# A change to a kernel

A Trainium2 kernel in Tile. Each change is traced through the code before it is run; then its result is given, and at the end why.

## The inputs

From the reference program:

~~~python
D_MODEL = 2048
BATCH = 1
SEQ = 256
DEPTH = 1
DEC_BATCH = 8
DEC_SEQ = 1
PAST_LEN = 2048
PAGE_SIZE = 128
D_MIX = D_MODEL
D_A = D_MIX // 2
D_B = D_MIX - D_A
H_A = 4
DK = D_A // H_A
DV = D_A // H_A
G_B = 8
CONV_W = 3
D_FF = 5504
CHUNK = 64
GATE_CAP = 15.0
EPS = 1e-6
D_IN_TOT = 4 * D_A + 2 * H_A + 3 * D_B
kernel_name = "hymba_mlstm_shortconv_macaron_step"
_drawn_inputs = setup_inputs
def setup_inputs(seed: int = 0) -> dict:
    key = jax.random.key(seed)
    ks = iter(jax.random.split(key, 32))
    f32 = jnp.float32
    def nrm(shape, scale):
        return jax.random.normal(next(ks), shape, f32) * scale
    def gain(shape):
        return 1.0 + nrm(shape, 0.05)
    b_in = jax.random.normal(next(ks), (DEPTH, H_A), f32) * 0.1
    b_fg = 3.0 + jax.random.normal(next(ks), (DEPTH, H_A), f32) * 0.1
    return {
        "x_prompt": nrm((BATCH, SEQ, D_MODEL), 1.0),
        "x_sample": nrm((DEC_BATCH, DEC_SEQ, D_MODEL), 1.0),
        "state_mlstm_C": nrm((DEPTH, DEC_BATCH, H_A, DK, DV), 0.1),
        "state_mlstm_n": nrm((DEPTH, DEC_BATCH, H_A, DK), 0.1),
        "state_mlstm_m": nrm((DEPTH, DEC_BATCH, H_A), 1.0),
        "state_conv": nrm((DEPTH, DEC_BATCH, CONV_W - 1, D_B), 1.0),
        "norm_ffn1": gain((DEPTH, D_MODEL)),
        "ffn1_gate": nrm((DEPTH, D_MODEL, D_FF), D_MODEL ** -0.5),
        "ffn1_up": nrm((DEPTH, D_MODEL, D_FF), D_MODEL ** -0.5),
        "ffn1_down": nrm((DEPTH, D_FF, D_MODEL), D_FF ** -0.5),
        "norm_mix": gain((DEPTH, D_MODEL)),
        "w_in": nrm((DEPTH, D_MODEL, D_IN_TOT), D_MODEL ** -0.5),
        "b_gates": jnp.concatenate([b_in, b_fg], axis=-1),
        "conv_w": nrm((DEPTH, CONV_W, D_B), CONV_W ** -0.5),
        "conv_b": nrm((DEPTH, D_B), 0.02),
        "norm_mlstm": gain((DEPTH, D_A)),
        "norm_conv": gain((DEPTH, D_B)),
        "w_out": nrm((DEPTH, D_MIX, D_MODEL), D_MIX ** -0.5),
        "norm_ffn2": gain((DEPTH, D_MODEL)),
        "ffn2_gate": nrm((DEPTH, D_MODEL, D_FF), D_MODEL ** -0.5),
        "ffn2_up": nrm((DEPTH, D_MODEL, D_FF), D_MODEL ** -0.5),
        "ffn2_down": nrm((DEPTH, D_FF, D_MODEL), D_FF ** -0.5),
        "norm_final": gain((D_MODEL,)),
    }
def setup_inputs(seed=0):
    import zlib
    import numpy as np
    out = dict(_drawn_inputs(seed))
    spreads = {}
    factors = {'conv_b': 4.82, 'norm_mlstm': 3.775, 'norm_ffn2': 3.65}
    for name, (base, spread) in spreads.items():
        noise = np.random.default_rng([zlib.crc32(name.encode()), seed]).standard_normal(out[name].shape)
        drawn = base * np.exp(spread * noise) if base else spread * noise
        out[name] = __import__('jax').numpy.asarray(drawn.astype(out[name].dtype))
    for name, factor in factors.items():
        out[name] = (out[name] * factor).astype(out[name].dtype)
    return out
~~~

## The kernel

This version passes the check below. Parts that the changes do not touch are left out, as marked.

~~~python
from contextlib import ExitStack
import concourse.bass as bass
import concourse.tile as tile
from concourse import mybir
from concourse.masks import make_identity
from concourse._compat import with_exitstack
F32 = mybir.dt.float32
F32R = mybir.dt.float32r
F16 = mybir.dt.float16
AF = mybir.ActivationFunctionType
ALU = mybir.AluOpType
D = 2048
KB = D // 128
SEQ = 256
NS = 8
T = SEQ + NS
DFF = 5504
NFB = DFF // 128
# ... lines 19 to 24 left out
WK = 8
WARM = 29
SW, SX, S3 = 2.0**14, 2.0**8, 2.0**8
SA = {"1": 2.0**9, "2": 2.0**7}
SEEN = 16
# ... lines 30 to 32 left out
SPANS = [slice(128, T), slice(0, 128)]
# ... lines 34 to 36 left out
SEVEN = list(range(7, 22, 3)) + list(range(22, NFB, 3))
TH = T // 2
# ... lines 39 to 47 left out
MIX_ORDER = "h0 c0 h1 c1 c2 h2 c3 c4 h3 c5 c6 c7 o0 o1 o2 o3 o4 o5 o6 o7".split()
# ... lines 49 to 51 left out
def weight_plan(a, apart=()):
    plan = []
    def add(key, src, n, m=128):
        parts = -(-n // WK)
        cut = [n * i // parts for i in range(parts + 1)]
        for k0, k1 in zip(cut, cut[1:]):
            plan.append((key, src[:, k0:k1, :], k1 - k0, m, 1))
    def ffn(layer, first):
        gu, d = a[f"w{layer}gu"], a[f"w{layer}d"]
        for half, blocks in enumerate(HALVES):
            for j in blocks:
                if j >= first and j not in apart:
                    add((layer, "g", j), gu[j, 0], KB)
                    add((layer, "u", j), gu[j, 1], KB)
            for db in range(KB):
                b0, b1 = blocks[0], blocks[-1] + 1
                add((layer, "d", half, db), d[db][:, b0:b1, :], b1 - b0)
    four = a["w1gu"][0:2].rearrange("j g p k m -> p (j g) k m")
    for k0, nk, j0, nj in FIRST:
        plan.append(("four", four[:, j0 : j0 + nj, k0 : k0 + nk, :], nj * nk, 128, nj))
    ffn("1", 2)
    add("gates", a["wg"], KB, 64)
    for item in MIX_ORDER:
        for b in mix_blocks(item):
            add(("in", b), a["win"][b], KB)
    half = KB // 2
    for k0 in (0, half):
        for db in range(2):
            add(("out", db), a["wout"][db][:, k0 : k0 + half], half)
    for db in range(2, KB):
        add(("out", db), a["wout"][db], KB)
    ffn("2", 0)
    return plan
def hymba_step(tc: tile.TileContext, a: dict):
    nc = tc.nc
    with tc.tile_pool(name="shared", bufs=1) as pool:
# ... lines 88 to 96 left out
        with tc.If(again == 0, preferred_fallthrough_block=False, label="held") as held:
            pass
        with held.Else():
            step(tc, a, shared)
@with_exitstack
def step(ctx: ExitStack, tc: tile.TileContext, a: dict, shared, bad=None):
# ... lines 103 to 105 left out
    half_size = bad is not None
    PART = F16 if half_size else F32R
    sw, sx, s3 = (SW, SX, S3) if half_size else (1.0, 1.0, 1.0)
    sa = SA if half_size else {"1": 1.0, "2": 1.0}
    AHEAD = 5 if half_size else 2
    queue = nc.gpsimd if half_size else nc.sync
    side = nc.gpsimd if half_size else nc.vector
    const = ctx.enter_context(tc.tile_pool(name="const", bufs=1))
    hpool = ctx.enter_context(tc.tile_pool(name="hpool", bufs=1))
    xpool = ctx.enter_context(tc.tile_pool(name="xpool", bufs=1))
    wpool = ctx.enter_context(tc.tile_pool(name="wpool", bufs=3))
    tmp = ctx.enter_context(tc.tile_pool(name="tmp", bufs=2))
    psum = ctx.enter_context(tc.tile_pool(name="psum", bufs=4, space=PSUM))
# ... lines 119 to 121 left out
    for kb in range(0, KB, 2):
        t = hpool.tile([128, 2, T], F32, name=f"h{kb}", tag=f"h{kb}")
        hpair.append(t)
        h += [t[:, 0, :], t[:, 1, :]]
    bg = const.tile([64, 1], F32, name="bg")
    queue.dma_start(bg, a["bg"])
# ... lines 128 to 130 left out
    if half_size:
# ... lines 132 to 138 left out
    if half_size:
        for _ in range(WARM):
            idle = psum.tile([128, 512], F32, tag="ps", name="idle", bufs=8)
# ... lines 142 to 145 left out
    for n, g in ((D, 1.0 / (sw * sx)), (D, 1.0), (HD, 1.0), (128, 1.0)):
# ... lines 147 to 150 left out
    if half_size:
        gains = const.tile([128, V_FIN], F32, name="gains")
    if half_size:
# ... lines 154 to 159 left out
    plan = weight_plan(a, SEVEN if half_size else ())
    ready = []
    def high(dst, src, scale=1.0):
        if half_size or not isinstance(scale, float):
            nc.scalar.activation(dst, src, AF.Copy, scale=scale)
        else:
            nc.scalar.copy(dst, src)
    def low(dst, src, hi, scale=1.0):
        hi = hi if half_size else hi.bitcast(F32)
        if half_size or not isinstance(scale, float):
            nc.vector.scalar_tensor_tensor(
                dst, src, scale, hi, op0=ALU.mult, op1=ALU.subtract
            )
        else:
            nc.vector.tensor_tensor(dst, src, hi, op=ALU.subtract)
    def fetch():
        if not plan:
            return
        key, src, n, m, several = plan.pop(0)
        raw = wpool.tile([128, WK, 128], F32, tag="wraw", name="wraw", bufs=AHEAD + 1)[:, :n, :m]
        dst = raw.rearrange("p (f k) m -> p f k m", f=several) if several > 1 else raw
        nc.sync.dma_start(dst, src)
        hi = wpool.tile([128, WK, 128], PART, tag="whi", name="whi", bufs=AHEAD + 1)
        lo = wpool.tile([128, WK, 128], PART, tag="wlo", name="wlo", bufs=AHEAD + 1)
# ... lines 184 to 195 stand in the diff
    def tick(step=None):
        if step is None:
            seq[0] = int(seq[0]) + 1
        else:
            seq[0] += step
        for fn, args in agenda.pop(seq[0], []):
            fn(*args)
    def bank():
        return psum.tile([128, 512], F32, tag="ps", name="ps", bufs=8)
    def three(ps, wh, wl, xk, first, last):
        nc.tensor.matmul(ps, wh, xk[:, 0, :], start=first, stop=False)
        nc.tensor.matmul(ps, wh, xk[:, 1, :], start=False, stop=False)
        nc.tensor.matmul(ps, wl, xk[:, 0, :], start=False, stop=last)
    def product(key, x, order, m=128):
        tick()
# ... lines 211 to 217 stand in the diff
            for i in range(n):
                three(
                    ps, hi[:, i, :m], lo[:, i, :m], x[order[k]], k == 0, k == len(order) - 1
                )
# ... lines 222 to 288 stand in the diff
            return lambda k: forms[k][:, :, n]
        work = (
            (p, 1, lambda k: x[k][:, :, left]), (p, 0, lambda k: x[k + 8][:, :, left]),
            (r, 0, form(3)),
        )
        if c == 1:
            work = (
                (q, 0, lambda k: x[k][:, :, right]), (q, 2, form(1)), (q, 1, form(0)),
                (p, 2, form(2)),
            )
        for f, (ps, col, b) in enumerate(work):
            out = ps[:, col * TH : (col + 1) * TH]
            for k in range(8):
                for term, (w, part) in enumerate(((hi, 0), (hi, 1), (lo, 0))):
                    nc.tensor.matmul(
                        out, w[:, f, k, :], b(k)[:, part, :], start=(k + term == 0),
                        stop=(k == 7 and term == 2),
                    )
            if f == 1:
                tick(0.5)
    def product_beside(key, x):
# ... lines 310 to 316 stand in the diff
            for k in range(0, n, 4):
                for term, (w, part) in enumerate(((hi, 0), (hi, 1), (lo, 0))):
                    for c in range(4):
                        nc.tensor.matmul(
                            ps[32 * c : 32 * c + 32], w[:, k + c, :32],
                            x[k0 + k + c][:, part, :], start=(k0 + k + term == 0),
                            stop=(k0 + k + 4 == KB and term == 2), tile_position=(0, 32 * c),
                        )
            if k0 + n < KB:
                fetch()
        return ps
    def products2(keys, x, order):
        ps = [bank()[:, :T] for _ in keys]
        k = 0
# ... lines 331 to 337 stand in the diff
                for i in range(n):
                    three(
                        ps[j], hi[:, i, :], lo[:, i, :], x[order[k + i]], k + i == 0,
                        k + i == len(order) - 1,
                    )
                fetch()
                if j == 0:
                    tick(0.5)
            k += n
        return ps
    def products_by_span(keys, x, order, spans):
        if len(spans) == 1:
            for key in keys:
                yield key, spans[0], product(key, x, order)
            return
        held = {key: [] for key in keys}
        for _ in range(len(ready) + len(plan)):
            if not ready:
                fetch()
            tile_ = ready.pop(0)
            held[tile_[0]].append(tile_)
            fetch()
        for cols in spans:
            for key in keys:
# ... lines 362 to 364 left out
                for n_, (_, hi, lo, n) in enumerate(held[key]):
                    for i in range(n):
                        three(
                            ps, hi[:, i, :], lo[:, i, :], x[order[k]][:, :, cols], k == 0,
                            k == len(order) - 1,
# ... lines 370 to 373 left out
                yield key, cols, ps
    def products4(x, ahead):
        ps = [bank()[:, :T] for _ in range(4)]
        ahead(FIRST[0])
        fetch()
        for g, (k0, nk, j0, nj) in enumerate(FIRST):
# ... lines 380 to 382 left out
            else:
                while len(ready) < AHEAD + 1:
                    fetch()
            _, hi, lo, _ = ready.pop(0)
            for n, (w, part) in enumerate(((hi, 0), (hi, 1), (lo, 0))):
# ... lines 388 to 394 left out
    def t264(tag, bufs=2, p=128):
        return tmp.tile([p, T], F32, tag=tag, name=tag, bufs=bufs)
    def split(dst, src, scale):
        high(dst[:, 0, :], src, scale)
        low(dst[:, 1, :], src, dst[:, 0, :], scale)
    stat = squares = None
    stats, norms, verdicts = [], [], []
    if half_size:
# ... lines 403 to 405 left out
        twins = const.tile([128, 2, 2 * len(SEVEN)], F32, name="twins")
        twin = iter(range(2 * len(SEVEN)))
    def watch(ps, rows=None):
        if half_size:
            j, n = len(stats), ps.shape[-1]
            stats.append(j)
            for r in rows or [slice(0, 128)]:
                nc.vector.tensor_reduce(
                    stat[r, j : j + 1], ps[r, n - SEEN : n], axis=mybir.AxisListType.X,
                    op=ALU.add, apply_absolute_value=True,
                )
    def watch_norm(ssum):
        if half_size:
            j = 2 * len(norms)
            norms.append(j)
            for i, op in enumerate((ALU.min, ALU.add)):
                nc.vector.tensor_reduce(
                    squares[:, j + i : j + i + 1], ssum, axis=mybir.AxisListType.X, op=op
                )
    def judge_pairs(pairs):
        one, other = pairs[:, 0], pairs[:, 1]
        n = one.shape[-1]
        ok = tmp.tile([128, 3, n], F32, tag="okp", name="okp", bufs=1)
# ... lines 429 to 440 left out
        nc.vector.tensor_reduce(all_ok, ok, axis=mybir.AxisListType.XY, op=ALU.min)
        verdicts.append(all_ok)
    def judge(x, bounds):
        n = x.shape[-1]
        ok = tmp.tile([128, NSTAT], F32, tag="ok", name="ok", bufs=1)[:, :n]
# ... lines 446 to 450 left out
        nc.vector.tensor_reduce(all_ok, ok, axis=mybir.AxisListType.X, op=ALU.min)
        verdicts.append(all_ok)
    def rsqrt(out, ssum, n, g=1.0, later=False):
        s = rs[n, g]
        w = ssum.shape[-1]
        narrow = w <= NS
        def part(tag):
            if narrow:
                return tmp.tile([128, NS], F32, tag=tag + "8", name=tag + "8", bufs=2)
            return t264(tag, 1)
        y = part("rs_y")
        nc.scalar.activation(
            y[:, :w], ssum, AF.Abs_reciprocal_sqrt, bias=eps[n, g], scale=1.0 / (n * s * s)
        )
        def newton():
# ... lines 466 to 469 left out
            nc.vector.scalar_tensor_tensor(
                q[:, :w], ssum, n * EPS, q[:, :w], op0=ALU.add, op1=ALU.mult
            )
            nc.vector.scalar_tensor_tensor(
                out, q[:, :w], 3.0 * n * s * s, y[:, :w], op0=ALU.add, op1=ALU.mult
# ... lines 475 to 478 left out
    def column_sums(*src):
        ps = bank()[:, : src[0].shape[-1]]
        for i, s in enumerate(src):
            nc.tensor.matmul(ps, ones, s, start=(i == 0), stop=(i == len(src) - 1))
        return ps
    class Norm:
        def __init__(self, tag, col):
            self.tag, self.col, self.x, self.acc = tag, col, [None] * KB, None
            self.forms = []
        def block(self, kb):
            self.cut(kb)
            self.square(kb)
        def cut(self, kb):
            x = xpool.tile([128, 2, T], PART, tag=f"x{kb}", name=f"x{self.tag}{kb}")
            gain = gains[:, self.col + kb : self.col + kb + 1]
            if half_size and self.col == V_N1 and kb == 0:
                nc.vector.tensor_scalar(
                    x[:, 0, :], h[0], vecs[:, self.col : self.col + 1], sx, op0=ALU.mult,
                    op1=ALU.mult,
                )
                nc.vector.tensor_scalar_mul(gains, vecs[:, :V_FIN], sx)
                low(x[:, 1, :], h[0], x[:, 0, :], gain)
            else:
                split(x, h[kb], gain)
            self.x[kb] = x
            return x
        def form(self, k):
            b = tmp.tile([128, 4, TH], F32, tag="form_b", name="form_b", bufs=1)
            t = tmp.tile([128, 4, TH], F32, tag="form_t", name="form_t", bufs=1)
            for i, kb in enumerate((k + 8, k)):
                nc.scalar.activation(
                    b[:, 2 * i : 2 * i + 2].rearrange("p s t -> p (s t)"), h[kb], AF.Copy,
                    scale=gains[:, self.col + kb : self.col + kb + 1],
                )
            nc.vector.tensor_tensor(t[:, 0:2], b[:, 1:4:2], b[:, 0:2], op=ALU.subtract)
            nc.vector.tensor_tensor(t[:, 2], b[:, 3], t[:, 0], op=ALU.subtract)
            nc.vector.tensor_tensor(t[:, 3], t[:, 2], b[:, 2], op=ALU.subtract)
            x = self.fpool.tile([128, 2, 4, TH], PART, tag=f"f{k}", name=f"f{k}")
            high(x[:, 0], t)
            low(x[:, 1], t, x[:, 0])
            self.forms.append(x)
        def square(self, kb):
            new = self.acc is None
            sq = t264("acc", 1) if new else t264("sq")
            side.tensor_tensor(sq, h[kb], h[kb], op=ALU.mult)
            if new:
                self.acc = sq
            else:
                side.tensor_tensor(self.acc, self.acc, sq, op=ALU.add)
        def square_pairs(self, pool, pairs):
            for i in pairs:
                sq = pool.tile([128, 2, T], F32, tag=f"f{i}", name=f"sq{i}")
                nc.scalar.activation(sq, hpair[i], AF.Square)
                if i == 0:
                    self.acc = sq
                else:
                    nc.vector.tensor_tensor(self.acc, self.acc, sq, op=ALU.add)
                if i == KB // 2 - 1:
                    acc = t264("acc", 1)
                    nc.vector.tensor_tensor(acc, self.acc[:, 0], self.acc[:, 1], op=ALU.add)
                    self.acc = acc
        def finish_span(self, cols, *rest):
            self.ssum = column_sums(self.acc[:, cols], *rest)
            newton = rsqrt(self.r[:, cols], self.ssum, D, later=True)
            if half_size:
                j = len(stats)
                stats.append(j)
                nc.scalar.activation(
                    t264("ta")[:, : cols.stop - cols.start], self.ssum, AF.Copy, scale=2.0**10,
                    accum_out=stat[:, j : j + 1],
                )
            return newton
        def finish(self, *rest):
            self.r = t264("rstd", 1)
            self.ssum = column_sums(self.acc, *rest)
            rsqrt(self.r, self.ssum, D, 1.0 / (sw * sx))
            at(2, watch_norm, self.ssum)
    def ffn(layer, norm, done, start=None, end=None):
        with ExitStack() as stack:
            apool = stack.enter_context(tc.tile_pool(name=f"act_{norm.tag}", bufs=1))
            norm.fpool = fpool = stack.enter_context(
                tc.tile_pool(name=f"forms_{norm.tag}", bufs=1)
            )
            early = {}
            def gate_up(j, which):
                return early.pop((j, which), None) or product((layer, which, j), norm.x, range(KB))
            first = True
            seven = {}
# ... lines 567 to 599 stand in the diff
                for i, j in enumerate(blocks):
                    if half_size and j in SEVEN:
                        order += [("seven", i, j, 0)]
                    elif half_size and j - 2 in SEVEN:
                        order += [("seven", i - 2, j - 2, 1), ("one", i, j, 0)]
                    else:
                        order += [("one", i, j, 0)]
                for kind, i, j, c in order:
# ... lines 608 to 614 stand in the diff
                    if first and start is not None:
                        ps4 = start()
                        for n, ps in enumerate(ps4):
                            early[n // 2, "gu"[n % 2]] = ps
                        for step, pairs in ((0, (0, 1, 2)), (1, (3, 4)), (1.5, (5, 6)), (2, (7,))):
                            at(step, norm.square_pairs, fpool, pairs)
                        tick(0)
                        for which in "gu":
                            early[2, which] = product((layer, which, 2), norm.x, range(KB))
# ... lines 624 to 629 stand in the diff
                        first = False
                    zg = t264("ta")
                    nc.vector.tensor_tensor(zg, pg, norm.r, op=ALU.mult)
                    watch(pg)
                    sg = t264("tb")
                    nc.scalar.activation(sg, zg, AF.Silu)
                    pu = gate_up(j, "u")
                    zu = t264("tc")
                    nc.vector.tensor_tensor(zu, pu, norm.r, op=ALU.mult)
# ... lines 639 to 644 stand in the diff
                        h[db], ps, 0.5 / (sw * sa[layer]), h[db], op0=ALU.mult, op1=ALU.add
                    )
                    if half == 1:
                        done(db)
                    watch(ps)
# ... lines 650 to 655 stand in the diff
        if j0 == 0:
            if k0:
                nc.sync.dma_start(
                    hpair[k0 // 2][:, k0 % 2 : k0 % 2 + n, :], a["xt"][:, k0 : k0 + n, :]
                )
            for kb in range(k0, k0 + n):
                n1.cut(kb)
# ... lines 663 to 668 stand in the diff
        bank=bank, at=at, tick=tick, queue=queue, side=side,
        beyond=beyond, half_size=half_size,
        watch=watch, high=high, low=low, PART=PART, s3=s3,
        out_scale=1.0 / (sw * s3),
    ))
    nf = Norm("f", V_FIN)
    spans = SPANS if half_size else [slice(0, T)]
    nf.r = t264("rstd", 1)
    def gained(kb, cols):
        gain = vecs[:, V_FIN + kb : V_FIN + kb + 1]
        nc.scalar.activation(h[kb][:, cols], h[kb][:, cols], AF.Copy, scale=gain)
    def done(kb):
        nf.square(kb)
        gained(kb, slice(0, T))
    def scaled(i, cols, dma):
        t = hpair[i][:, :, cols]
        r = nf.r[:, cols].unsqueeze(1).to_broadcast([128, 2, cols.stop - cols.start])
# ... lines 686 to 688 left out
    def end(keys, act, order, scale):
        sums, late = [], []
        def early_span(cols, sums):
            nf.finish_span(cols, *sums)()
# ... lines 693 to 695 left out
            late.append(cols)
        for key, cols, ps in products_by_span(keys, act, order, spans):
            db = key[-1]
            t = h[db][:, cols]
            nc.vector.scalar_tensor_tensor(t, ps, scale, t, op0=ALU.mult, op1=ALU.add)
            sq = t264("sq")[:, : cols.stop - cols.start]
            nc.vector.tensor_tensor(sq, t, t, op=ALU.mult)
            sums.append(sq)
            if cols is spans[0]:
# ... lines 705 to 707 left out
            elif cols is not spans[-1]:
                at(1.5, early_span, cols, sums)
                sums = []
        newton = nf.finish_span(cols, *sums)
# ... lines 712 to 717 left out
    def judge_early():
        early.append(len(stats))
        judge(stat[:, : early[0]], SUMS)
        judge(squares, SQUARES)
        judge(twins.rearrange("p g n -> p (g n)"), SUMS)
        judge_pairs(twins)
    def judge_late():
        late = stat[:, early[0] : len(stats)]
        n = len(stats) - early[0]
        ok = tmp.tile([128, 2, n], F32, tag="ok", name="ok", bufs=1)
# ... lines 728 to 737 left out
    if half_size:
# ... lines 739 to 743 left out
    if half_size:
# ... lines 745 to 748 left out
        tc.mark_branch_hint_location("held", "LikelyTaken", engines=BRANCHING)
        tc.no_sync_barrier()
    for i in range(1 + half_size, NP):
        scaled(i, cols, queues[i])
def mix(tc, a, nm, n2, h, e):
    nc = tc.nc
    const, tmp, psum, vecs, zeros, ones = (
        e["const"], e["tmp"], e["psum"], e["vecs"], e["zeros"], e["ones"])
    ident, bg = e["ident"], e["bg"]
    product, split, rsqrt, column_sums, t264 = (
        e["product"], e["split"], e["rsqrt"], e["column_sums"], e["t264"])
    bank, at, tick, queue, side = e["bank"], e["at"], e["tick"], e["queue"], e["side"]
    watch, high, low, PART = e["watch"], e["high"], e["low"], e["PART"]
    all_k = range(KB)
    def project(b, out=None, tag="ta"):
        ps = product(("in", b), nm.x, all_k)
        z = out if out is not None else t264(tag)
# ... lines 766 to 769 left out
    keep = outer.enter_context(tc.tile_pool(name="keep", bufs=1))
    x3 = [None] * 16
    for cb in range(8):
        x3[8 + cb] = keep.tile([128, 2, T], PART, tag=f"yb{cb}", name=f"yb{cb}")
    ha = [keep.tile([128, 2, T], F32, tag=f"ha{i}", name=f"ha{i}") for i in range(NH)]
    inner = ExitStack()
    mp = inner.enter_context(tc.tile_pool(name="mixp", bufs=1))
    def gates_scaled():
        nc.vector.tensor_tensor(zg, psg, nm.r[:64], op=ALU.mult)
        watch(psg, [slice(0, 4), slice(32, 36)])
    zg = t264("ta", p=64)
    if e["half_size"]:
        rows64 = mp.tile([128, 64], F32, name="rows64")
        nc.vector.memset(rows64, 0.0)
        for g in range(2):
            nc.vector.tensor_reduce(
                rows64[:, 32 * g : 32 * g + 16],
                ident.rearrange("p (c g r) -> p g r c", c=4, g=2)[:, g],
                axis=mybir.AxisListType.X, op=ALU.add,
            )
        beside = e["product_beside"]("gates", nm.x)
        parts = t264("tb")
        nc.scalar.copy(parts, beside)
        psg = bank()[:64, :T]
        def gates_add():
            nm.finish()
            nc.tensor.matmul(psg, rows64, parts, start=True, stop=True)
# ... lines 797 to 804 left out
    gl = mp.tile([64, T], F32, name="gl")
    la, lb, lc = (t264(tag, p=64) for tag in ("sq", "tc", "yc"))
    f = slice(32, 64)
# ... lines 808 to 817 left out
    queue.dma_start(m0, a["m0"])
    buf = mp.tile([128, 8, NS, 2], F32, name="buf")
    queue.dma_start(buf, a["conv0"])
    ua = mp.tile([128, 8, SEQ + 2 + 3 * NS], F32, name="ua")
    uas = ua[:, :, SEQ + 2 :].rearrange("p c (b j) -> p c b j", j=3)
    side.memset(ua[:, :, 0:2], 0.0)
    at(2, lambda: side.tensor_copy(uas[:, :, :, 0:2], buf))
# ... lines 825 to 835 left out
    def gates_series():
        for n in (13, 11, 9, 7, 5, 3):
            nc.vector.scalar_tensor_tensor(
                lc[f], lc[f], 1.0 / n, lb[f], op0=ALU.add, op1=ALU.mult
            )
    def gates_rows():
        nc.vector.scalar_tensor_tensor(lc[f], lc[f], 1.0, la[f], op0=ALU.add, op1=ALU.mult)
        nc.vector.tensor_scalar_min(lb[f], gl[f], 0.0)
        nc.vector.scalar_tensor_tensor(gl[f], lc[f], -2.0, lb[f], op0=ALU.mult, op1=ALU.add)
        nc.vector.tensor_copy(rows[:, 0, :], gl[32:36, :SEQ])
        nc.vector.tensor_tensor_scan(
            rows[:, 1, :], rows[:, 0, :], gl[0:4, :SEQ], 0.0, op0=ALU.add, op1=ALU.max
        )
        queue.dma_start(drows, rows)
        queue.dma_start(a["m_p"], rows[:, 1, SEQ - 1 : SEQ])
    def gates_by_token():
        pst = bank()
        for sb in range(2):
            nc.tensor.transpose(
                pst[:, 64 * sb : 64 * sb + 64], gl[:, 128 * sb : 128 * sb + 128], ident[:64, :64]
            )
        nc.tensor.transpose(pst[:8, 128:192], gl[:, SEQ:T], ident[:64, :64])
        for sb in range(2):
            nc.tensor.transpose(
                pst[:, 192 + 4 * sb : 196 + 4 * sb], rows[:, 1, 128 * sb : 128 * sb + 128],
# ... lines 861 to 870 left out
        nc.vector.tensor_tensor(mi, gs[:, 32:36], m0, op=ALU.add)
        nc.vector.tensor_tensor(ms, mi, gs[:, 0:4], op=ALU.max)
        nc.vector.tensor_tensor(si, mi, ms, op=ALU.subtract)
        nc.vector.tensor_tensor(wi, gs[:, 0:4], ms, op=ALU.subtract)
        nc.scalar.activation(sm[:, 2:4, :], sm[:, 2:4, :], AF.Exp)
        nc.scalar.activation(em, ms, AF.Exp, scale=-1.0)
        queue.dma_start(dsi, si)
        queue.dma_start(sib, dsi.partition_broadcast(128))
        queue.dma_start(a["m_s"], ms)
    for n, fn in (
        (2, gates_cap), (3, gates_log), (3, gates_series), (4, gates_rows), (5.5, gates_by_token)
    ):
        at(n, fn)
    class Head:
        def __init__(self, hd):
            self.hd = hd
            self.n = mp.tile([8, HD], F32, tag="n", name="n")
            queue.dma_start(self.n, a["n0"][:, hd])
# ... lines 889 to 897 left out
            for n, b in enumerate(head_blocks(hd)):
                t = mp.tile([128, T], F32, tag=f"qkv{n}", name="qkv", bufs=2)
                qkv.append(project(b, out=t))
# ... lines 901 to 926 left out
            at(13.5, self.norm)
            at(14.5, self.scale)
        def load_decays(self):
            self.bc = mp.tile([128, 2, SEQ], F32, tag="bc", name="bc", bufs=1)
            queue.dma_start(self.bc, drows[self.hd].partition_broadcast(128))
        def mask_log_f(self):
            self.ex = []
            for sb in range(2):
                w = SEQ - 128 * sb
                x = mp.tile([128, w], F32, tag=f"ex{sb}", name="ex", bufs=2)
                if e["half_size"]:
                    nc.gpsimd.affine_select(
                        x, self.bc[:, 0, 128 * sb :], pattern=[[1, w]], compare_op=ALU.is_gt,
                        fill=0.0, base=0, channel_multiplier=-1,
                    )
                else:
                    nc.vector.tensor_tensor(
                        x, self.bc[:, 0, 128 * sb :], e["beyond"][:, :w], op=ALU.mult
                    )
                self.ex.append(x)
        def decays(self):
            for sb, x in enumerate(self.ex):
                w = SEQ - 128 * sb
                nc.vector.tensor_tensor_scan(
                    x, x, zeros[:, :w], icol[:, sb, self.hd : self.hd + 1],
                    op0=ALU.add, op1=ALU.add,
                )
                nc.vector.tensor_tensor(x, x, self.bc[:, 1, 128 * sb :], op=ALU.subtract)
# ... lines 955 to 957 left out
        def mask_decays(self):
            for x in self.ex:
                if e["half_size"]:
# ... lines 961 to 968 left out
        def scores(self):
            self.ps = ps = bank()
            for sb in range(2):
                w = SEQ - 128 * sb
                for i in range(2):
                    nc.tensor.matmul(
                        ps[:, 256 * sb : 256 * sb + w],
                        self.k[i][:, 128 * sb : 128 * sb + 128], self.q[i][:, 128 * sb : SEQ],
                        start=(i == 0), stop=(i == 1),
                    )
        def weigh(self):
            self.p = []
            for sb in range(2):
                w = SEQ - 128 * sb
                t = mp.tile([128, w], F32, tag=f"p{sb}", name="p")
                nc.vector.scalar_tensor_tensor(
                    t, self.ps[:, 256 * sb : 256 * sb + w], 1.0 / 16.0, self.ex[sb],
                    op0=ALU.mult, op1=ALU.mult,
                )
                self.p.append(t)
        def by_token(self):
            self.pk, self.pv = pk, pv = bank(), bank()
            for sb in range(2):
                for i in range(2):
                    c = slice(256 * sb + 128 * i, 256 * sb + 128 * i + 128)
                    s = slice(128 * sb, 128 * sb + 128)
                    nc.tensor.transpose(pk[:, c], self.k[i][:, s], ident)
                    nc.tensor.transpose(pv[:, c], self.v[i][:, s], ident)
        def keys_values(self):
            pk, pv = self.pk, self.pv
            self.vt = vt = mp.tile([128, 2, HD + 1], F32, tag="vt", name="vt")
            side.memset(vt[:, :, HD : HD + 1], 1.0)
            self.kt = kt = mp.tile([128, 2, HD], F32, tag="kt", name="kt")
            for sb in range(2):
                w = SEQ - 128 * sb
                nc.vector.tensor_scalar(
                    kt[:, sb, :], pk[:, 256 * sb : 256 * sb + 256],
                    self.ex[sb][:, w - 1 : w], 1.0 / 16.0, op0=ALU.mult, op1=ALU.mult,
                )
            nc.scalar.copy(vt[:, :, :HD], pv.rearrange("p (s c) -> p s c", s=2))
        def outputs(self):
            self.po = [bank()[:, : HD + 1] for _ in range(2)]
            for tb, po in enumerate(self.po):
                for sb in range(tb + 1):
                    c = 128 * (tb - sb)
                    nc.tensor.matmul(
                        po, self.p[sb][:, c : c + 128], self.vt[:, sb, :],
                        start=(sb == 0), stop=(sb == tb),
                    )
        def size(self):
            self.den = mp.tile([128, 2], F32, tag="den", name="den", bufs=2)
            for tb, po in enumerate(self.po):
                nc.scalar.activation(self.den[:, tb : tb + 1], po[:, HD : HD + 1], AF.Abs)
# ... lines 1022 to 1024 left out
        def spread(self):
            self.ss = ss = mp.tile([128, 2], F32, tag="ss", name="ss", bufs=2)
            for tb, po in enumerate(self.po):
                junk = mp.tile([128, HD], F32, tag="jkh", name="jkh")
                nc.scalar.activation(
                    junk, po[:, :HD], AF.Square, scale=self.den[:, tb : tb + 1],
                    accum_out=ss[:, tb : tb + 1],
                )
        def root(self):
            self.rt = mp.tile([128, 2], F32, tag="rt", name="rt", bufs=2)
# ... lines 1035 to 1149 left out
        def norm(self):
            self.rs = mp.tile([128, NS], F32, tag="rs8", name="rs8")
            sums = column_sums(self.sq[:, 0, :], self.sq[:, 1, :])
# ... lines 1153 to 1159 left out
    class Conv:
# ... lines 1161 to 1202 left out
        def sums(self):
# ... lines 1204 to 1211 left out
        def high(self):
            high(x3[8 + self.cb][:, 0, :], self.y, e["s3"])
        def low(self):
            t = x3[8 + self.cb]
            low(t[:, 1, :], self.y, t[:, 0, :], e["s3"])
    class Gate:
        def __init__(self, ob):
            self.ob = ob
            self.z = project(O + ob, tag="zo" if e["half_size"] else "ta")
            steps = (1, 1.5, 2, 2) if ob == last[-1] else (1.5, 2, 2.5, 3)
# ... lines 1222 to 1250 left out
    with tc.tile_pool(name="x3a", bufs=1, reuse_waits="tile") as x3p:
# ... lines 1252 to 1262 left out
        order = list(range(8, 16)) + list(range(8))
# ... lines 1264 to 1276 left out
def kernel(**inputs):
# ... lines 1278 to 1294 left out
    order = list(range(8, 16)) + list(range(8))
# ... lines 1296 to 1340 left out
~~~

## The check

Each version is built for the chip and then run in the instruction-level simulator with its race detector on. The run must end, and the outputs must be finite and agree with the reference within bounds. A version can fail by a data race, a semaphore race, a deadlock, NaN or inf, wrong values, a read of memory that it has not written, or a refusal by the build. The simulator fills memory that was never written with NaN and refuses most reads of bytes that still belong to an earlier tile. Tile gives a tile its slot at its first write; tiles of one tag take their slots in the order in which the code first writes them, while other ready work may be reordered; a deadlock over slots is found when the kernel is built.

## Change 1, to the kernel above

~~~diff
--- before.py
+++ after.py
@@ -184,12 +184,23 @@
         pairs = [(raw, (hi, lo), slice(0, m))]
         if half_size and key == "gates":
             pairs = [(raw[:, :, 32 * g :], (hi, lo), slice(16 * g, 16 * g + 16)) for g in (0, 1)]
+        lows = []
         for src, (h_, l_), cols in pairs:
             h_, l_ = h_[:, :n, cols], l_[:, :n, cols]
             src = src[:, :, : cols.stop - cols.start]
             high(h_, src, sw)
-            low(l_, src, h_, sw)
-        ready.append((key, hi, lo, n))
+            lows.append((l_, src, h_, sw))
+        release()
+        held.append((lows, (key, hi, lo, n)))
+        if not lag[0]:
+            release()
+    held, lag = [], [False]
+    def release():
+        for lows, tile_ in held:
+            for x in lows:
+                low(*x)
+            ready.append(tile_)
+        held.clear()
     seq, agenda = [0], {}
     def at(delta, fn, *args):
         agenda.setdefault(int(seq[0]) + delta, []).append((fn, args))
@@ -211,7 +222,7 @@
         ps = bank()[:m, :T]
         k, half = 0, 0.5
         while k < len(order):
-            while plan and len(ready) < AHEAD:
+            while plan and len(ready) + len(held) < AHEAD:
                 fetch()
             got, hi, lo, n = ready.pop(0)
             assert got == key, (got, key)
@@ -222,67 +233,68 @@
                 k += 1
             if k < len(order):
                 fetch()
-            if pieces:
-                next(pieces[0], None)
+            prepare_step()
             tick(half)
             half = 0
         return ps
-    pieces, formed = [], ([], [])
+    steps, step_no, formed = {}, [None], {}
     def prepare(pool, layer):
         gu = a[f"w{layer}gu"]
+        ks = [slice(0, 4), slice(4, 8)]
+        raws = [None, None]
+        steps.clear()
+        step_no[0] = None
         def load(j, c):
-            raw = pool.tile([128, 4, 4, 128], F32, tag="raw", name="sraw", bufs=2)
+            raws[c] = raw = pool.tile([128, 4, 4, 128], F32, tag="raw", name="sraw", bufs=2)
             for g in range(2):
                 blocks = gu[j, g].rearrange("p (s k) m -> p s k m", s=2)
-                nc.sync.dma_start(raw[:, 2 * g : 2 * g + 2], blocks[:, :, 4 * c : 4 * c + 4, :])
-            return raw
-        raws = [load(SEVEN[0], c) for c in range(2)]
+                nc.sync.dma_start(raw[:, 2 * g : 2 * g + 2], blocks[:, :, ks[c], :])
+        def blocks(j, c):
+            if c == 0:
+                formed[j, 0] = [
+                    pool.tile([128, 3, 8, 128], PART, tag=f"sa{i}", name=f"sa{i}")
+                    for i in range(2)
+                ]
+            high(formed[j, 0][0][:, :, ks[c]], raws[c][:, 0:3], sw)
+        def blocks_low(j, c):
+            hi, lo = formed[j, 0]
+            low(lo[:, :, ks[c]], raws[c][:, 0:3], hi[:, :, ks[c]], sw)
+        sums = [None]
+        def all_sums(j, c):
+            raw = raws[c]
+            if c == 0:
+                formed[j, 1] = [
+                    pool.tile([128, 4, 8, 128], PART, tag=f"sb{i}", name=f"sb{i}")
+                    for i in range(2)
+                ]
+            sums[0] = s = pool.tile([128, 4, 4, 128], F32, tag="ssum", name="ssum")
+            nc.vector.tensor_tensor(s[:, 2], raw[:, 2], raw[:, 3], op=ALU.add)
+            nc.vector.tensor_tensor(s[:, 3], s[:, 2], raw[:, 1], op=ALU.subtract)
+            nc.vector.tensor_tensor(
+                s[:, 0:2], raw[:, 0:4:2],
+                s[:, 3].unsqueeze(1).to_broadcast([128, 2, 4, 128]), op=ALU.subtract,
+            )
+            high(formed[j, 1][0][:, :, ks[c]], s, sw)
+        def sums_low(j, c):
+            hi, lo = formed[j, 1]
+            low(lo[:, :, ks[c]], sums[0], hi[:, :, ks[c]], sw)
         for n, j in enumerate(SEVEN):
-            after = SEVEN[n + 1 : n + 2]
-            while formed[0]:
-                yield
-            ahi, alo = (
-                pool.tile([128, 3, 8, 128], PART, tag=f"sa{i}", name=f"sa{i}") for i in range(2)
-            )
+            for s, fn, c in (
+                (2, blocks, 0), (3, blocks_low, 0), (3, blocks, 1), (4, blocks_low, 1),
+                (5, all_sums, 0), (6, sums_low, 0), (8, all_sums, 1), (9, sums_low, 1),
+            ):
+                steps.setdefault(8 * n + s, []).append((fn, j, c))
             for c in range(2):
-                k = slice(4 * c, 4 * c + 4)
-                high(ahi[:, :, k], raws[c][:, 0:3], sw)
-                low(alo[:, :, k], raws[c][:, 0:3], ahi[:, :, k], sw)
-                if c == 0:
-                    yield
-            formed[0].append((ahi, alo))
-            for c in range(2):
-                k = slice(4 * c, 4 * c + 4)
-                raw = raws[c]
-                sums = pool.tile([128, 4, 4, 128], F32, tag="ssum", name="ssum")
-                nc.vector.tensor_tensor(sums[:, 2], raw[:, 2], raw[:, 3], op=ALU.add)
-                nc.vector.tensor_tensor(sums[:, 3], sums[:, 2], raw[:, 1], op=ALU.subtract)
-                yield
-                while formed[1]:
-                    yield
-                if c == 0:
-                    bhi, blo = (
-                        pool.tile([128, 4, 8, 128], PART, tag=f"sb{i}", name=f"sb{i}")
-                        for i in range(2)
-                    )
-                nc.vector.tensor_tensor(
-                    sums[:, 0:2], raw[:, 0:4:2],
-                    sums[:, 3].unsqueeze(1).to_broadcast([128, 2, 4, 128]), op=ALU.subtract,
-                )
-                high(bhi[:, :, k], sums, sw)
-                yield
-                low(blo[:, :, k], sums, bhi[:, :, k], sw)
-                if after:
-                    raws[c] = load(after[0], c)
-                if c == 0:
-                    yield
-            formed[1].append((bhi, blo))
-            yield
-    def chunk_by_seven(c, x, forms, banks):
+                s = 0 if n == 0 else 8 * n + (-2, 0)[c]
+                steps.setdefault(s, []).append((load, j, c))
+    def prepare_step():
+        if step_no[0] is not None:
+            for fn, j, c in steps.get(step_no[0], ()):
+                fn(j, c)
+            step_no[0] += 1
+    def chunk_by_seven(j, c, x, forms, banks):
         tick()
-        while not formed[c]:
-            next(pieces[0])
-        hi, lo = formed[c].pop(0)
+        hi, lo = formed.pop((j, c))
         p, q, r = banks
         left, right = slice(0, TH), slice(TH, T)
         def form(n):
@@ -310,7 +322,7 @@
         tick()
         ps = bank()[:, :T]
         for k0 in range(0, KB, WK):
-            while plan and len(ready) < AHEAD:
+            while plan and len(ready) + len(held) < AHEAD:
                 fetch()
             got, hi, lo, n = ready.pop(0)
             assert got == key and n == WK, (got, key, n)
@@ -331,7 +343,7 @@
         while k < len(order):
             tick()
             for j, key in enumerate(keys):
-                while plan and len(ready) < AHEAD:
+                while plan and len(ready) + len(held) < AHEAD:
                     fetch()
                 got, hi, lo, n = ready.pop(0)
                 assert got == key, (got, key)
@@ -567,33 +579,35 @@
             def activated(j, i, zu, sg):
                 nc.vector.tensor_tensor(zu, zu, sg, op=ALU.mult)
                 act[j] = t = apool.tile([128, 2, T], PART, tag=f"a{i}", name=f"a{i}")
-                split(t, zu, sa[layer])
+                high(t[:, 0, :], zu, sa[layer])
+                at(1.5, low, t[:, 1, :], zu, t[:, 0, :], sa[layer])
             def by_seven(j, i):
                 p, q, r = (b[:, : 3 * TH].rearrange("p (n t) -> p n t", n=3) for b in seven[j])
                 m1 = tmp.tile([128, TH], F32, tag="m1", name="m1", bufs=1)
                 nc.scalar.copy(m1, p[:, 0])
                 y = tmp.tile([128, 7, TH], F32, tag="y7", name="y7", bufs=1)
+                z = y[:, 0:4].rearrange("p (g s) t -> p g (s t)", g=2)
+                sg = t264("tb")
                 def twice(v):
                     return v.unsqueeze(1).to_broadcast([128, 2, TH])
-                nc.vector.tensor_tensor(y[:, 0:5:4], p[:, 1:3], twice(m1), op=ALU.add)
-                nc.vector.tensor_tensor(y[:, 5:7], q[:, 1:3], twice(y[:, 4]), op=ALU.add)
-                nc.vector.tensor_tensor(y[:, 1:4:2], q[:, 0:2], y[:, 5:7], op=ALU.add)
-                nc.vector.tensor_tensor(y[:, 2], y[:, 6], r[:, 0], op=ALU.subtract)
-                n = next(twin)
-                nc.vector.tensor_reduce(
-                    twins[:, :, n], y[:, 1:4:2, TH - SEEN :], axis=mybir.AxisListType.X,
-                    op=ALU.add, apply_absolute_value=True,
-                )
-                z = y[:, 0:4].rearrange("p (g s) t -> p g (s t)", g=2)
-                nc.vector.tensor_tensor(
-                    z, z, norm.r.unsqueeze(1).to_broadcast([128, 2, T]), op=ALU.mult
-                )
-                sg = t264("tb")
-                nc.scalar.activation(sg, z[:, 0], AF.Silu)
-                activated(j, i, z[:, 1], sg)
+                def halves():
+                    nc.vector.tensor_tensor(y[:, 0:5:4], p[:, 1:3], twice(m1), op=ALU.add)
+                    nc.vector.tensor_tensor(y[:, 5:7], q[:, 1:3], twice(y[:, 4]), op=ALU.add)
+                    nc.vector.tensor_tensor(y[:, 1:4:2], q[:, 0:2], y[:, 5:7], op=ALU.add)
+                    nc.vector.tensor_tensor(y[:, 2], y[:, 6], r[:, 0], op=ALU.subtract)
+                    nc.vector.tensor_reduce(
+                        twins[:, :, next(twin)], y[:, 1:4:2, TH - SEEN :],
+                        axis=mybir.AxisListType.X, op=ALU.add, apply_absolute_value=True,
+                    )
+                    nc.vector.tensor_tensor(
+                        z, z, norm.r.unsqueeze(1).to_broadcast([128, 2, T]), op=ALU.mult
+                    )
+                    nc.scalar.activation(sg, z[:, 0], AF.Silu)
+                at(1, halves)
+                at(2, activated, j, i, z[:, 1], sg)
             if half_size:
                 spool = stack.enter_context(tc.tile_pool(name=f"seven_{norm.tag}", bufs=1))
-                pieces[:] = [prepare(spool, layer)]
+                prepare(spool, layer)
             for half, blocks in enumerate(HALVES):
                 act = {}
                 order = []
@@ -608,7 +622,7 @@
                     if kind == "seven":
                         if c == 0:
                             seven[j] = [bank() for _ in range(3)]
-                        chunk_by_seven(c, norm.x, norm.forms, seven[j])
+                        chunk_by_seven(j, c, norm.x, norm.forms, seven[j])
                         if c == 1:
                             by_seven(j, i)
                         continue
@@ -624,6 +638,9 @@
                     if half_size and j == 3:
                         for k in range(8):
                             at(k + 1, norm.form, k)
+                    if half_size and j == SEVEN[0] - 2:
+                        step_no[0] = 0
+                    lag[0] = step_no[0] is not None
                     pg = gate_up(j, "g")
                     if first:
                         norm.finish()
@@ -639,6 +656,9 @@
                     activated(j, i, zu, sg)
                     watch(pu)
                 apart = 2 if half == 1 and end is not None else 0
+                left, step_no[0] = step_no[0], None
+                lag[0] = False
+                release()
                 for db in range(KB - apart):
                     ps = product((layer, "d", half, db), act, list(blocks))
                     nc.vector.scalar_tensor_tensor(
@@ -650,6 +670,7 @@
                 if apart:
                     keys = [(layer, "d", half, db) for db in range(KB - apart, KB)]
                     end(keys, act, list(blocks), 0.5 / (sw * sa[layer]))
+                step_no[0] = left
     n1 = Norm("1", V_N1)
     def ahead(part):
         k0, n, j0, _ = part
@@ -663,6 +684,7 @@
     nm = Norm("m", V_MIX)
     ffn("1", n1, nm.block, lambda: products4(n1.x, ahead))
     n2 = Norm("2", V_N2)
+    step_no[0] = None
     mix(tc, a, nm, n2, h, dict(
         const=const, tmp=tmp, psum=psum, ident=ident, ones=ones, zeros=zeros, vecs=vecs, bg=bg,
         product=product, product_beside=product_beside, products2=products2, split=split, rsqrt=rsqrt, column_sums=column_sums, t264=t264,
~~~

### Trace

1. Hunks in order.
- `fetch`: the `low` calls move into `held`. `release()` emits them at the next fetch, or at once when `lag[0]` is false. Tags wraw, whi and wlo are touched, 6 slots each in the half-size path (`AHEAD + 1`).
- `product`, `product_beside`, `products2`: the fill test counts `len(held)`.
- `prepare`: the generator becomes a `steps` table driven by `prepare_step`. Tags raw (2 slots), ssum, sa0/1 and sb0/1 (1 each) are touched.
- `chunk_by_seven`: takes `formed.pop((j, c))`.
- `activated`: `low` of the activation is deferred by `at(1.5, ...)`. It touches a{i} and reads zu (tag tc, 2 slots) or y7 (1 slot).
- `by_seven`: vector work is deferred one tick, `activated` two. Three PSUM banks, y7, m1 and tb are touched.
- `ffn` and the call before `mix`: `step_no`, `lag` and `release()` are set around the down products.

2. Does a popped weight tile always have its low half emitted? In `fetch` number N+1 the order is DMA, `high(N+1)`, `release()`, which emits `low(N)` and appends tile N to `ready`; only then is N+1 held. `ready.pop(0)` therefore only sees tiles whose `low` is in the code already. `held` has at most one entry, so while `plan` is non-empty `len(ready) + len(held) >= 5` leaves at least four in `ready`. The risk is `fetch` returning early on an empty plan with one tile still held. Before the down loop come `lag[0] = False` and `release()`, and the plan's last entries are down tiles, so the held list is empty by then.

3. Slots of that lag. After a pop four tiles remain, one is in use, and the fetch after its matmuls makes six: within six slots. raw(N+6) needs `low(N)`, emitted at fetch N+1. hi(N+6) needs the matmuls of tile N, already in the code, whose `low` is earlier still. No cycle. `products_by_span` has its own local `held`, a dict, which does not touch the closure's list. `products4` loops on `len(ready) < AHEAD + 1`; it is called from `start()` at the first block, where `lag[0]` is still False, so the loop ends.

4. Step counts. `prepare_step()` stands outside `if k < len(order)`, so each 16-block product with two tiles takes two steps. `step_no[0] = 0` is set at j = 5: 5g has steps 0, 1; 5u 2, 3; 6g 4, 5; 6u 6, 7. Then chunk (7, 0) pops; its entries are at 2, 3, 3, 4. 8g and 8u take 8 to 11, then chunk (7, 1) pops; its entries are at 5, 6, 8, 9. Blocks 9 take 12 to 15, then chunk (10, 0) pops, made at 10 to 12. A group is 8 steps, matching `8 * n`.

5. Middle and last trips. The line defining `HALVES` is left out; the seam in `SEVEN` at 22 agrees with a split there, and `i - 2` with `j - 2` needs each group of three in one half. Half 0 then uses steps 0 to 47. Chunk (22, 0) needs 42 to 44, done. `left` restores 48, and (22, 1) needs 45, 46, 48, 49: steps 48 to 51 run in block 23. For n = 11, j = 40, the last entry is 97; block 41 runs 96 to 99 before chunk (40, 1) at block 42. Every key is present when popped.

6. Are single-slot tiles overwritten early? sa of n = 1 is first written at step 10, after chunk (7, 0), which stands between 7 and 8. sb of n = 1 is first written at 13, after chunk (7, 1), between 11 and 12. ssum is made at 5, read at 6, remade at 8. raw: `load` for n = 1, c = 0 is at step 6, after `all_sums` at 5; c = 1 is at step 8, the same step as `all_sums(…, 1)` of n = 0. The order inside that list matters: the n = 0 entry was appended in the previous trip, so the sums read the old `raws[1]` first. Both n = 0 loads are at step 0, before the first read at 2. Shapes agree: `hi[:, :, ks[c]]` is [128, 3, 4, 128], as is `raws[c][:, 0:3]`.

7. `by_seven` with the chunk at integer tick X. `halves` runs at X+1, at the top of `product(9, "g")`, before that product's `bank()`, so the three banks have their readers in the code before a new bank is asked for. `activated` runs at X+2, at the top of 9u, after y and `sg` are written. The seven's `sg` takes its tb slot at X+1 and block 9's after 9g: two slots, two tiles. The deferred `low` falls at X+3.5, inside the next chunk's `tick(0.5)` at `f == 1`. y7 is written again at about X+7. m1 is read at X+1 and rewritten six ticks after X. `norm.r` exists since the first block.

8. Can a down product read `t[:, 1, :]` before `low` is emitted? For 42, `activated` runs in tick S and `low` is due at S+1.5. The first down product ticks to S+1, multiplies its first tile, then `tick(half)` reaches S+1.5. With 21 blocks the tiles are 7 each, and indices 18 and 20 (blocks 40, 42) lie in the third. With 22 blocks the cuts are 0, 7, 14, 22, and 19 and 21 lie in the third. The write precedes the read in the code, and Tile draws the semaphore. `act[40]` itself is set at the 42u tick.

9. Tag tc at the start of layer 1. Blocks 0, 1 and 2 take all products from `early`, with no tick between, so zu0, zu1 and zu2 are written before any deferred `low`. Two slots: zu2 waits for zu0, whose last reader `low` stands later in the code, at product (3, "g"), tick +1.5. Is that a slot cycle? `low(0)` needs zu0, the hi half of a0 and its own a0 slot; none depends on zu2 or on block 3. It is other ready work, which may be moved ahead of the waiting write; first writes of one tag are held in code order. No cycle closes, though this rests on that reordering. Later blocks are at least two ticks apart, so the lag of 1.5 fits.

10. The fallback path (`half_size` false) keeps `step_no[0]` None, so `lag[0]` is False and `fetch` acts as before; the tc case of step 9 recurs and closes alike. `step_no[0] = None` before `mix` keeps stray steps out, and `prepare` resets it for layer 2 after `steps.clear()`. Names `release`, `held` and `prepare_step` are bound before any call. Operands keep their engines: no GpSimd access to PSUM is added, which the Trainium skill's PSUM page forbids. No tile grows.

11. Weighing: no printed line gives a missing writer, a clash of slots or a changed sum. The riskiest new access is the third zu in tag tc, closed by `low` being independent of it and free to move; next is the late `low` before the first down product, closed by `tick(half)` after its first tile. Forecast: the version passes, a slot deadlock at the build being the main remaining risk.

Verdict before the run: it passes the check (chance of passing: 83 in 100).

### Result

The version deadlocked.

~~~text
DeadlockException: Deadlock detected!
Tile wraw_1010 (needed by I-1011, InstDMACopy from kernel.py::181) is waiting for a slot of tag 'wraw' (without tag= or offset=, a tile's tag is its name) of pool 'wpool' (bufs=6); all of that tag's slots are held by wraw_775, wraw_805, wraw_856, wraw_886, wraw_933, wraw_963.
Tile tc_758 (needed by I-759, InstTensorTensor from kernel.py::655) is waiting for a slot of tag 'tc' (without tag= or offset=, a tile's tag is its name) of pool 'tmp' (bufs=2); all of that tag's slots are held by tc_736, tc_747.
If the tiles on a line above must be live at the same time, raise bufs= for their tag or give some of them another tag.
  line 1344, in kernel: with tile.TileContext(nc) as tc:
~~~

## Trying a fix

Step 9 names the place, but its escape by reordering fails. The second line of the message is the root: zu2 (tc_758, written by I-759) waits for zu0 and zu1 (tc_736, tc_747). Blocks 0 to 2 come from `early` without a tick, so both tiles await the `low` that `at(1.5, ...)` emits only inside product (3, "g"), after I-759. That is Vector work behind a Vector write that waits for it. The six wraw tiles likely follow: their `low` calls also stand behind I-759, so wraw_1010 finds no slot. The change set this off by replacing `split`. One repair is to emit these lows before the third write. While `early` is non-empty the next block brings no tick, so only then is `low` called at once; a third slot would cost space in a shared tag.

~~~diff
--- before.py
+++ after.py
@@ -581,5 +581,8 @@
                 act[j] = t = apool.tile([128, 2, T], PART, tag=f"a{i}", name=f"a{i}")
                 high(t[:, 0, :], zu, sa[layer])
-                at(1.5, low, t[:, 1, :], zu, t[:, 0, :], sa[layer])
+                if early:
+                    low(t[:, 1, :], zu, t[:, 0, :], sa[layer])
+                else:
+                    at(1.5, low, t[:, 1, :], zu, t[:, 0, :], sa[layer])
             def by_seven(j, i):
                 p, q, r = (b[:, : 3 * TH].rearrange("p (n t) -> p n t", n=3) for b in seven[j])
~~~

At blocks 0 and 1 `early` still holds block 2's products, so both lows precede the third zu. At block 2 it is empty; that low falls in product (3, "g"), before zu3 at (3, "u"). Later zu tiles stand two ticks apart, and y7 has six. No tile or slot is added, and the immediate form is the one that passed before. The remaining risk is a fault in the seven-product steps that the early deadlock hid. Chance of passing: 86 in 100.

The patched version passed the check.

The run confirms, in the simulator and not on a chip, that calling `low` at once while `early` holds products clears the deadlock, and that no second fault that the check finds stood behind it. It cures the fault: the third zu's write now follows its releasing read. Blocks 0 and 1 give up the deferral; the rest of the change stays. The patch changes no `wraw` line and adds no slot, yet that wait is gone too, which bears out that the `wraw` line was a consequence.

## Why change 1 failed

The rule is a count: at most `bufs` tiles of a tag may be first written and still await their last use (here a read) in the code, unless one of those uses can be moved ahead of the waiting write. Inside `tc.manual_schedule()`, which this kernel enters in a line left out, each engine issues its instructions in the order written, so here that read could not be moved ahead. The count comes from the printed code, with its three zu and two slots; that the ordering did not move `low` forward is borne out by the message and by the passing patch.

What protected these lines before the change was `split`, which placed `low` directly after `high` and so before the next block's zu.

On a chip. The build stops while the instructions are being ordered, so no program exists and nothing reaches a chip.

The trace in hindsight. Step 9 made the right count and then let "other ready work, which may be moved ahead of the waiting write" close the case; here it was not moved. Both instructions are issued with `nc.vector`.

Step 10's "the tc case of step 9 recurs and closes alike" repeats the error for the fallback path, where the `at(1.5, ...)` defers too; the patched version mends both paths with the same line. Step 11's finding that no printed line gives "a clash of slots" is false and rests on the same reordering, though it rightly named a slot deadlock as the main remaining risk. Step 9's closing words, on later blocks at least two ticks apart, hold.

To carry over. When a change defers a tile's last read, count the tiles of its tag that the code has first written and that still await their last use, including stretches with no tick such as precomputed blocks. If they exceed `bufs`, do not rely on the reordering to bring the releasing read forward on an engine that `tc.manual_schedule()` orders.
